# A change to a kernel

A Trainium2 kernel in raw Bass. Each change is traced through the code before it is run; then its result is given, and at the end why.

## The inputs

From the reference program:

~~~python
D_MODEL = 2048
BATCH = 1
SEQ = 256
DEPTH = 1
M_HEADS = 4
M_HEAD_DIM = 256
M_WIDTH = M_HEADS * M_HEAD_DIM
M_CHUNK = 64
M_CONV = 4
A_HEADS = 8
A_HEAD_DIM = 128
A_WIDTH = A_HEADS * A_HEAD_DIM
MOBA_BLOCK = 256
MOBA_TOPK = 3
Q_CHUNK = 16
REL_BUCKETS = 32
REL_MAX_DIST = 128
N_GROUPS = 4
EXP_PER_GROUP = 8
N_EXPERTS = N_GROUPS * EXP_PER_GROUP
TOP_K_IN_GROUP = 2
D_FF_EXPERT = 256
N_BRANCH = 2
RMS_EPS = 1e-6
LN_EPS = 1e-5
IN_COLS = 4 * M_WIDTH + 2 * M_HEADS + 3 * A_WIDTH + N_BRANCH * D_MODEL
kernel_name = 'hybrid_mlstm_moba_hmoe'
_drawn_inputs = setup_inputs
def setup_inputs(seed: int = 0) -> dict:
    key = jax.random.key(seed)
    ks = jax.random.split(key, 20)
    f32 = jnp.float32
    def nrm(k, shape, scale):
        return jax.random.normal(k, shape, f32) * scale
    i_bias = nrm(ks[4], (DEPTH, M_HEADS), 0.1)
    f_bias = jnp.linspace(3.0, 6.0, M_HEADS, dtype=f32)[None, :] + nrm(ks[5], (DEPTH, M_HEADS), 0.1)
    return {
        'x': nrm(ks[0], (BATCH, SEQ, D_MODEL), 1.0),
        'norm1_g': 1.0 + nrm(ks[1], (DEPTH, D_MODEL), 0.02),
        'w_in': nrm(ks[2], (DEPTH, D_MODEL, IN_COLS), D_MODEL ** -0.5),
        'conv_w': nrm(ks[3], (DEPTH, M_CONV, 2 * M_WIDTH), M_CONV ** -0.5),
        'if_bias': jnp.concatenate([i_bias, f_bias], axis=-1),
        'mnorm_g': 1.0 + nrm(ks[6], (DEPTH, M_WIDTH), 0.02),
        'w_branch_m': nrm(ks[7], (DEPTH, M_WIDTH, D_MODEL), M_WIDTH ** -0.5),
        'w_branch_a': nrm(ks[8], (DEPTH, A_WIDTH, D_MODEL), A_WIDTH ** -0.5),
        'w_out': nrm(ks[9], (DEPTH, D_MODEL, D_MODEL), D_MODEL ** -0.5),
        'rel_bias': nrm(ks[10], (REL_BUCKETS, A_HEADS), 0.5),
        'norm2_g': 1.0 + nrm(ks[11], (DEPTH, D_MODEL), 0.02),
        'w_grp': nrm(ks[12], (DEPTH, D_MODEL, N_GROUPS), D_MODEL ** -0.5),
        'b_grp': nrm(ks[13], (DEPTH, N_GROUPS), 0.01),
        'w_exp': nrm(ks[14], (DEPTH, D_MODEL, N_EXPERTS), D_MODEL ** -0.5),
        'b_exp': nrm(ks[15], (DEPTH, N_EXPERTS), 0.01),
        'w1': nrm(ks[16], (DEPTH, N_EXPERTS, D_MODEL, D_FF_EXPERT), D_MODEL ** -0.5),
        'w3': nrm(ks[17], (DEPTH, N_EXPERTS, D_MODEL, D_FF_EXPERT), D_MODEL ** -0.5),
        'w2': nrm(ks[18], (DEPTH, N_EXPERTS, D_FF_EXPERT, D_MODEL), D_FF_EXPERT ** -0.5),
        'final_g': 1.0 + nrm(ks[19], (D_MODEL,), 0.02),
    }
def setup_inputs(seed=0):
    import zlib
    import numpy as np
    out = dict(_drawn_inputs(seed))
    spreads = {}
    factors = {'mnorm_g': 3.285, 'b_grp': 4.928, 'b_exp': 11.581, 'final_g': 8.509, 'norm2_g': 2.76}
    for name, (base, spread) in spreads.items():
        noise = np.random.default_rng([zlib.crc32(name.encode()), seed]).standard_normal(out[name].shape)
        drawn = base * np.exp(spread * noise) if base else spread * noise
        out[name] = __import__('jax').numpy.asarray(drawn.astype(out[name].dtype))
    for name, factor in factors.items():
        out[name] = (out[name] * factor).astype(out[name].dtype)
    return out
~~~

## The kernel

This version passes the check below. Parts that the changes do not touch are left out, as marked.

~~~python
from contextlib import ExitStack, contextmanager
import numpy as np
import concourse.bass as bass
from concourse import mybir
F32 = mybir.dt.float32
F32R = mybir.dt.float32r
I32 = mybir.dt.int32
ALU = mybir.AluOpType
ACT = mybir.ActivationFunctionType
AX = mybir.AxisListType
ds = bass.ds
P = 128
T = 256
TT = T // P
D = 2048
DC = D // P
M_HEADS, M_DIM = 4, 256
# ... lines 18 to 22 left out
GROUPS, PER_GROUP = 4, 8
EXPERTS = GROUPS * PER_GROUP
# ... lines 25 to 27 left out
MASKED = -1e30
# ... lines 29 to 33 left out
UNIT = 256
# ... lines 35 to 47 left out
UNITS_OUT = D // UNIT
# ... lines 49 to 54 left out
UNITS = UNIT_OUT + UNITS_OUT
# ... lines 56 to 60 left out
N_PAIRS = EXPERTS // 2
# ... lines 62 to 74 left out
def first_unit(i, u):
    return isinstance(i, int) and i == 0 and u == 0
def last_unit(i, u):
    return isinstance(i, int) and i > 0 and u == 1
class Steps:
    def __init__(self, eng, sem):
        self.eng, self.sem, self.n, self.loops = eng, sem, 0, []
    def done(self, ins):
        ins.then_inc(self.sem, 1)
        self.n += 1
        value = self.n
        for i, per in self.loops:
            value = i * per + value
        self.eng.wait_ge(self.sem, value)
    @contextmanager
    def loop(self, start, end, per):
        entered = self.n
        with self.eng.Fori(start, end) as i:
# ... lines 93 to 97 left out
        self.n = entered + (end - start) * per
def layer(nc, x, norm1_g, w_in, conv_w, if_bias, mnorm_g, w_branch_m, w_branch_a, w_out, rel_bias,
          norm2_g, w_grp, b_grp, w_exp, b_exp, w1, w3, w2, final_g, onehot, out):
    ctx = ExitStack()
    with ctx:
        place = {"at": 2048, "end": 229 * 1000}
        def sb(name, shape, dt=F32, at=None):
# ... lines 105 to 108 left out
            assert where + size <= place["end"], (name, where + size)
            return nc.alloc_sbuf_tensor_at(name, shape, dt, offset=where)
        def sem(name):
            return ctx.enter_context(nc.semaphore(name))
        KB = 1024
# ... lines 114 to 132 left out
        AT_W2 = (place["end"] - 16 * KB) // 32 * 32
# ... lines 134 to 140 left out
        ident = sb("ident", [P, P])
        ones = sb("ones", [P, P])
        upto = sb("upto", [P, P])
        before = sb("before", [P, P])
# ... lines 145 to 148 left out
        stat = sb("stat", [P, 64])
# ... lines 150 to 165 left out
        AT_CONV = place["at"]
# ... lines 167 to 188 left out
        x2u = sb("x2u", [P, 2, TT, UNIT], at=AT_CONV + 12 * KB)
        x2T = sb("x2T", [P, 2, 2, T], at=AT_CONV + 16 * KB)
# ... lines 191 to 194 left out
        fold_r = sb("fold_r", [P, GROUPS + EXPERTS], at=AT_CONV + 6400)
        lgT = sb("lgT", [P, T], at=AT_CONV + 6656)
        place["at"] = AT_PHASE + 2 * KB + 256
        brt = sb("brt", [P, GROUPS + EXPERTS])
        sq2 = sb("sq2", [P, TT, UNITS_OUT])
        lr = sb("lr", [P, TT, GROUPS + EXPERTS])
        iota_e = sb("iota_e", [P, EXPERTS])
# ... lines 202 to 205 left out
        rt = sb("rt", [P, 5, TT, EXPERTS])
        sc = sb("sc", [P, 12, TT])
        table = sb("table", [P, 2, EXPERTS])
        oh = sb("oh", [P, TT, 2, EXPERTS])
        mk = sb("mk", [P, TT, EXPERTS], F32R)
        wt = sb("wt", [P, TT, EXPERTS])
        rank = sb("rank", [P, TT, EXPERTS])
# ... lines 213 to 215 left out
        pos = sb("pos", [P, TT, EXPERTS])
        starts = sb("starts", [P, EXPERTS, CHUNKS])
        starts_i = sb("starts_i", [1, EXPERTS, CHUNKS], I32)
# ... lines 219 to 221 left out
        rms_diag = sb("rms_diag", [P, TT, P])
# ... lines 223 to 240 left out
        ps = ctx.enter_context(nc.psum_tensor("ps", [P, 8, 512], F32))
        rev_dram = nc.dram_tensor("rev_dram", (A_HEADS, REV), F32, kind="Internal").ap()
        x_loaded = [sem("x_loaded_0"), sem("x_loaded_1")]
        par_loaded, late_loaded = sem("par_loaded"), sem("late_params_loaded")
        ident_ready, consts = sem("ident_ready"), sem("consts_ready")
        raw_loaded = [sem(f"raw_loaded{i}") for i in range(RAW)]
        rounded, split, used, acc_free = sem("rounded"), sem("split"), sem("used"), sem("acc_free")
        dve_s, pool_s = sem("dve_step"), sem("pool_step")
        squares, normed, turned, hi_ready, bank_free, first_rounded = (sem(n) for n in (
            "squares", "normed", "turned", "hi_ready", "bank_free", "first_weights_half_rounded"))
        param_turned, param_ready, wif_hi, wif_ready = (sem(n) for n in (
            "param_turned", "param_ready", "wif_hi", "wif_ready"))
        rev_summed, rev_ready, rev_stored, flip_loaded = (sem(n) for n in (
            "rev_summed", "rev_ready", "rev_stored", "bias_loaded"))
        conv_ready, conv_sig, first_tap, silu_done = (sem(n) for n in (
            "conv_ready", "conv_sigmoid", "first_tap", "silu_done"))
        if_products, if_copied, if_summed, absf_ready, expf_ready, onef_ready, lnf_ready, ls_ready, cum_summed, aa_ready = (
 sem(n) for n in ("if_products", "if_copied", "if_summed", "absf_ready", "expf_ready", "onef_ready", "lnf_ready",
                             "ls_ready", "cum_summed", "aa_ready"))
        aa_turned, aaT_ready, aa_spread, negM_ready, negM_turned, negMT_ready, mt_ready, expm_ready = (
            sem(n) for n in ("aa_turned", "aaT_ready", "aa_spread", "negM_ready", "negM_turned",
                             "negMT_ready", "mt_ready", "expm_ready"))
        o_ready, staged = sem("o_sigmoid_ready"), sem("staged")
        logits, scores, decay_arg, decay_exp = (sem(n) for n in (
            "logits_summed", "scores_summed", "decay_arg", "decay_exp"))
        negmax, prob_exp, prob_ready, scored_ready = (sem(n) for n in (
            "negmax_ready", "prob_exp", "prob_ready", "scored_ready"))
        prob_turned, num_summed, probT_ready, hm_ready, ha_summed, hm_turned, br_hi, br_lo = (
            sem(n) for n in ("prob_turned", "num_summed", "probT_ready", "hm_ready", "ha_summed",
                             "hm_turned", "branch_hi", "branch_lo"))
        root_go, root_done, gate_sig, y_sum, y_hi, y_ready = (sem(n) for n in (
            "root_go", "root_done", "gate_sigmoid", "y_sum", "y_hi", "y_ready"))
        x2_loaded, x2_ready, moe_par, iotas = (sem(n) for n in (
            "x2_loaded", "x2_ready", "expert_params_loaded", "iotas_ready"))
        squares2, x2_turned, x2T_ready, routed, wrt_ready = (sem(n) for n in (
            "squares2", "x2_turned", "x2T_ready", "router_summed", "router_weights_ready"))
        x2hi_ready, x2lo_ready = sem("x2hi_ready"), sem("x2lo_ready")
        lg_summed, lg_ready = sem("logits_by_expert_summed"), sem("logits_by_expert_copied")
        gexp_go, gexp_done, mk_ready, rank_summed, sel_ready, xg_summed, xg_act, xg_dve, tab_ready = (
            sem(n) for n in ("group_exp_go", "group_exp_done", "chosen_ready", "rank_summed",
                             "selection_ready", "gathered", "gathered_even", "gathered_odd",
                             "table_ready"))
        w13_loaded = [[sem(f"{w}_loaded_{h}") for h in ("first", "second")] for w in ("w1", "w3")]
        w2_loaded = [sem(f"w2_loaded{slot}") for slot in range(2)]
        w2_last = [sem(f"w2_last_piece{n}_loaded") for n in range(4)]
        w2_fourteenth = [sem(f"w2_pair14_piece{n}_loaded") for n in range(4)]
        xe_ready, h_parts, sg_ready, hid_ready, hid_turned, hidT_ready, y_summed, ys_ready = (
# ... lines 288 to 293 stand in the diff
        mix_ready, mix_turned, slots_ready, scattered, added, ys_rounded = (sem(n) for n in (
            "mix_ready", "mix_turned", "slots_ready", "scattered", "added", "ye_rounded"))
        fing_loaded, squares3, squares_total, out_stored, x2g_ready = (sem(n) for n in (
            "final_g_loaded", "squares3", "squares_total", "out_stored", "x2g_ready"))
        out_left = [sem("out_left_0"), sem("out_left_1")]
        out_right = [sem("out_right_0"), sem("out_right_1")]
        dve_x = sem("dve_expert_step")
        win_v = w_in.rearrange("(h k p) n -> p h k n", h=2, p=P)
        wout_v = w_out.rearrange("(h k p) n -> p h k n", h=2, p=P)
        wbm_v = w_branch_m.rearrange("(k p) n -> p k n", p=P)
        wba_v = w_branch_a.rearrange("(k p) n -> p k n", p=P)
        x_v = x.rearrange("(t p) d -> p t d", p=P)
        out_v = out.rearrange("(t p) d -> p t d", p=P)
        w1_v = w1.rearrange("e (p c) f -> p e c f", c=DC)
        w3_v = w3.rearrange("e (p c) f -> p e c f", c=DC)
        w2_v = w2.rearrange("e (p j) n -> p e j n", p=P)
        def group_place(g):
            return g % 4 // 2, g // 4 * 2 + g % 2
        def halves_sum(bank):
            return bank.rearrange("p (a n) -> p n a", a=2)
        tail_groups = [(0, 0), (1, 0), (0, 1), (1, 1), (0, 2), (1, 2), (0, 3), (1, 3)]
        tail_banks = (6, 7, 0, 1)
        LAST_COLUMNS = 5
        DVE_SQUARES = (0, 7)
        LAST = N_PAIRS - 1
        def gather_bank(c):
            return (c + 2) % 8 if c < 14 else c - 12
        def by_most(eng, experts):
            eng.wait_ge(tab_ready, 1)
# ... lines 323 to 329 left out
        def passes(eng, chunks, steps=None, per=0):
# ... lines 331 to 340 left out
        def _(sp):
# ... lines 342 to 379 left out
            with sp.Fori(1, UNITS_OUT // 2) as i:
# ... lines 381 to 386 left out
            def load_steps(b, e, w, first, end, loaded):
                sp.dma_start(w13[b][:, w, first:end], (w1_v, w3_v)[w][:, e, first:end]).then_inc(loaded, 16)
# ... lines 389 to 402 left out
            sp.wait_ge(x2lo_ready, UNITS_OUT)
# ... lines 404 to 468 left out
            def load_final_g(chunks):
                sp.wait_ge(xe_ready, EXPERTS * chunks)
# ... lines 471 to 473 left out
            for t, first, end, ready, count in ((1, 0, 1, out_left[1], 1), (1, 1, 2, out_left[1], 2), (0, 0, 2, out_left[0], 1),
                                                (1, 2, 4, out_right[1], 2), (0, 2, 4, out_right[0], 2)):
                cols = slice(first * quarter, end * quarter)
# ... lines 477 to 480 left out
        def _(pool):
# ... lines 482 to 485 left out
            steps.done(pool.memset(ident[:], 0.0))
            pool.affine_select(out=ident[:], in_=ident[:], compare_op=ALU.not_equal, fill=1.0, base=0,
# ... lines 488 to 498 left out
            choose(mask_ts, ALU.is_ge, MASKED, 0, [[-1, P]], 1)
            choose(mask_st, ALU.is_ge, MASKED, 0, [[1, P]], -1)
            choose(pick, ALU.not_equal, 1.0, 0, [[-1, M_HEADS], [0, P]], 1).then_inc(consts, 1)
            def root(col, n, turn):
                pool.wait_ge(root_go, turn)
                pool.tensor_tensor(stat[:, col:col + n], stat[:, col:col + n], power[:, 0:n], ALU.pow).then_inc(root_done, 1)
# ... lines 505 to 521 left out
            pool.wait_ge(x2_ready, UNITS_OUT + 1)
            pool.iota(iota_e[:], pattern=[[1, EXPERTS]], base=-SLOTS, channel_multiplier=0,
# ... lines 524 to 537 left out
        def _(act):
# ... lines 539 to 542 left out
            for t in range(TT):
                act.wait_ge(x_loaded[t], 16)
                act.activation(xsq[:, t, 0:D // 2], xin[:, t, 0:D // 2], ACT.Square,
                               accum_out=stat[:, t:t + 1]).then_inc(squares, 1)
            def round_half(q, turn, half):
# ... lines 548 to 550 left out
                act.activation(wsplit[:, q % 2, :, 0], wraw[:, q % RAW], ACT.Copy).then_inc(rounded, 1)
# ... lines 552 to 555 left out
            for g in range(DC // 2):
                if g == 0:
                    act.wait_ge(raw_loaded[0], 16)
                    act.activation(wsplit[:, 0, 0:HALF_K // 2, 0], wraw[:, 0, 0:HALF_K // 2], ACT.Copy).then_inc(first_rounded, 1)
                    act.activation(wsplit[:, 0, HALF_K // 2:, 0], wraw[:, 0, HALF_K // 2:], ACT.Copy).then_inc(rounded, 1)
# ... lines 561 to 564 left out
                for c in range(2):
                    act.activation(act_split[:, 2 * g + c, 0], ps[:, g, c * T:(c + 1) * T], ACT.Copy,
                                   scale=params[:, G1_ROW + 2 * g + c:G1_ROW + 2 * g + c + 1]).then_inc(hi_ready, 1)
# ... lines 568 to 573 left out
            def conv_pair(i):
                for u in range(2):
# ... lines 576 to 582 left out
                    for b in range(2):
                        last = act.activation(conv[:, u, b], pre[:, b, 0:T], ACT.Copy,
                                              scale=params[:, ds(i * 4 + (CONV_ROW + 2 * u + b), 1)])
# ... lines 586 to 589 left out
            act.activation(wif[:, :, 0], wif_raw[:], ACT.Copy).then_inc(wif_hi, 1)
# ... lines 591 to 597 left out
            act.activation(lsg[:], lsg[:], ACT.Exp, scale=-1.0).then_inc(expf_ready, 1)
# ... lines 599 to 610 left out
            act.activation(expm[:], expm[:], ACT.Exp, scale=-1.0).then_inc(expm_ready, 1)
            round_one(UNIT_VA, 5, UNITS_VA // 2 - 1)
            with act.Fori(0, M_HEADS) as i:
# ... lines 614 to 620 left out
                for a in range(2):
                    act.wait_ge(negmax, i * 2 + (a + 1))
                    act.activation(prob[:, a, 0:P], prob[:, a, 0:P], ACT.Exp,
                                   bias=stat[:, 8 + 2 * a:9 + 2 * a], accum_out=stat[:, 12 + 2 * a:13 + 2 * a])
                    act.activation(prob[:, a, P:REV], prob[:, a, P:REV], ACT.Exp,
                                   bias=stat[:, 9 + 2 * a:10 + 2 * a],
                                   accum_out=stat[:, 13 + 2 * a:14 + 2 * a]).then_inc(prob_exp, 1)
                for q in range(4, 8):
                    ahead(q)
                for a in range(2):
                    act.wait_ge(ha_summed, i * 2 + (a + 2))
                    act.activation(br_split[:, ds(i * 2 + (8 + a), 1), 0], ps[:, 4 + a, 0:T], ACT.Copy).then_inc(br_hi, 1)
                act.wait_ge(hm_turned, i + 2)
                for c in range(2):
                    act.activation(br_split[:, ds(i * 2 + c, 1), 0], ps[:, 6, c * T:(c + 1) * T], ACT.Copy,
                                   scale=params[:, ds(i * 2 + (MN_ROW + c), 1)]).then_inc(br_hi, 1)
# ... lines 637 to 643 left out
            def y_round(n):
                act.wait_ge(y_sum, n + 2)
                act.activation(act_split[:, ds(n * 2, 2), 0], bsum[:, 0], ACT.Copy).then_inc(y_hi, 1)
            def branch_pair(i):
                for u in range(2):
                    round_one(UNIT_BRANCH, 2 * u + 3, i)
                    if not first_unit(i, u):
                        y_round(i * 2 + (u - 1))
                    round_one(UNIT_BRANCH, 2 * u + 4, i)
            branch_pair(0)
            with act.Fori(1, UNITS_BRANCH // 2) as i:
                branch_pair(i)
            y_round(UNITS_BRANCH - 1)
            act.dma_start(wrt[:, :, 0:GROUPS], w_grp.rearrange("(c p) n -> p c n", p=P)).then_inc(moe_par, 16)
            act.dma_start(wrt[:, :, GROUPS:GROUPS + EXPERTS], w_exp.rearrange("(c p) n -> p c n", p=P)).then_inc(moe_par, 16)
            act.dma_start(brt[:, 0:GROUPS], b_grp.partition_broadcast(P)).then_inc(moe_par, 16)
            act.dma_start(brt[:, GROUPS:], b_exp.partition_broadcast(P)).then_inc(moe_par, 16)
            def x2T_copy(u, n):
                act.wait_ge(x2_turned, n + 1)
                act.activation(x2T[:, u], ps[:, u], ACT.Copy).then_inc(x2T_ready, 1)
            def out_unit(i, u, end=False):
                n = i * 2 + u
                cols = ds(i * (2 * UNIT) + u * UNIT, UNIT)
                if not (end and u == 1):
                    round_one(UNIT_OUT, 2 * u + 3, i)
                if not first_unit(i, u):
                    x2T_copy(1 - u, n - 1)
                if not end:
# ... lines 672 to 678 stand in the diff
                if not first_unit(i, u):
                    act.wait_ge(squares2, n)
                for t in range(TT):
                    last = act.activation(sqs[:, t], x2u[:, u, t], ACT.Square, accum_out=sq2[:, t, ds(n, 1)])
                last.then_inc(squares2, 1)
            for u in range(2):
                out_unit(0, u)
            with act.Fori(1, UNITS_OUT // 2 - 1) as i:
                for u in range(2):
# ... lines 688 to 693 stand in the diff
                                      accum_out=sc[:, 2, t:t + 1])
            last.then_inc(gexp_done, 1)
            act.wait_ge(gexp_go, 2)
            act.activation(sc[:, 6], sc[:, 5], ACT.Exp).then_inc(gexp_done, 1)
            for c in range(0, DC, 2):
                act.wait_ge(xg_summed, c + 1)
                act.activation(xg[:, c, 0:PAIRS], ps[:, gather_bank(c)], ACT.Copy, scale=g2T[:, c:c + 1]).then_inc(xg_act, 1)
            def silu_and_turn(s):
                act.wait_ge(h_parts, s * PARTS + 3)
                act.wait_ge(slots_ready, s + 2)
                act.wait_ge(hid_ready, s + 1)
                act.activation(sg[:], ps[:, 0, 0:FF], ACT.Sigmoid, scale=slot_rms[:, 0:1]).then_inc(sg_ready, 1)
                act.wait_ge(hid_turned, s + 2)
                act.wait_ge(y_summed, s * 4 + 1)
                act.activation(hidT[:].rearrange("p f n -> p (f n)"), ps[:, 1, 0:FC * P], ACT.Copy).then_inc(hidT_ready, 1)
                act.wait_ge(scattered, s * GROUPS_OUT + 1)
            def ys_round(s, n, end):
                act.wait_ge(y_summed, s * 4 + (end + 1))
                act.activation(ys_hi[:, n * 512:end * 512], ps[:, 2 + n:2 + end].rearrange("p a n -> p (a n)"),
                               ACT.Copy).then_inc(ys_rounded, 1)
            def experts(chunks):
                act.activation(spare[:], ident[:, 0:1], ACT.Sigmoid)
                act.wait_ge(x2_whole, TT)
                with act.Fori(0, N_PAIRS if chunks > 1 else LAST) as i:
                    with passes(act, chunks) as c:
                        s = i * chunks + c
                        silu_and_turn(s)
                        ys_round(s, 0, 2)
# ... lines 722 to 740 left out
            act.wait_ge(root_done, M_HEADS + 4)
            act.wait_ge(x2g_ready, LAST_COLUMNS)
            act.wait_ge(squares3, GROUPS_OUT)
            def scaled(t, cols):
                return act.activation(fin[:, t, cols], x2g[:, t, cols], ACT.Copy, scale=stat[:, 42 + t:43 + t])
# ... lines 746 to 748 left out
        def _(pe):
            pe.wait_ge(ident_ready, 1)
            for n in range(WARM):
                pe.matmul(ps[:, 6, 0:P], ident[:], ident[:], start=True, stop=True)
# ... lines 753 to 762 left out
            pe.transpose(ps[:, 7, P:P + PARAM_ROWS], param_rows[:], ident[0:PARAM_ROWS, 0:PARAM_ROWS]).then_inc(param_turned, 1)
# ... lines 764 to 848 left out
            for t in range(TT):
                last = pe.transpose(ps[0:M_HEADS, 6, t * P:(t + 1) * P], aa[:, t], ident[:])
# ... lines 851 to 859 left out
            for t in range(TT):
                last = pe.transpose(ps[0:M_HEADS, 7, t * P:(t + 1) * P], negM[:, t], ident[:])
            last.then_inc(negM_turned, 1)
            with pe.Fori(0, M_HEADS) as i:
# ... lines 864 to 881 left out
                for a in range(2):
                    pe.wait_ge(prob_ready, i * 2 + (a + 1))
                    for c in range(3):
                        last = pe.transpose(ps[:, 4 + a, c * P:(c + 1) * P], prob[:, a, c * P:(c + 1) * P], ident[:])
# ... lines 886 to 897 left out
                    pe.matmul(ps[:, 4 + a, 0:T], v_h[:, 0], probT[:, a, 0:T], start=True, stop=False)
                    pe.matmul(ps[:, 4 + a, P:T], v_h[:, 1], probT[:, a, T:REV], start=False, stop=True).then_inc(ha_summed, 1)
                pe.wait_ge(hm_ready, i + 1)
                for c in range(2):
                    for t in range(TT):
                        last = pe.transpose(ps[:, 6, c * T + t * P:c * T + (t + 1) * P], hm[:, t, c * P:(c + 1) * P], ident[:])
                last.then_inc(hm_turned, 1)
                gate_half(6)
                gate_half(7)
            pe.wait_ge(br_lo, M_HEADS + 1)
            def branch_pair(i):
                for q in range(PAIR_HALVES):
                    pe.wait_ge(split, i * PAIR_HALVES + (2 * UNIT_BRANCH + q + 1))
                    if q % 2 == 0:
                        pe.wait_ge(acc_free, i * 2 + (UNIT_BRANCH + q // 2 - 1))
                    w = wsplit[:, q % 2]
                    for b in range(2):
                        bank = ps[:, 4 * (1 - q // 2) + 2 * (q % 2) + b]
                        for k in range(HALF_K):
                            a = br_split[:, (q % 2) * HALF_K + k]
                            hi, lo = (w[:, k, part, b * P:(b + 1) * P] for part in range(2))
                            if last_unit(i, q // 2):
                                pe.matmul(bank[:, 0:T], hi, a[:, 0], start=k == 0, stop=False)
                                pe.matmul(bank[:, 0:T], hi, a[:, 1], start=False, stop=False)
                            else:
                                pe.matmul(bank, hi, a, start=k == 0, stop=False)
                            last = pe.matmul(bank[:, 0:T], lo, a[:, 0], start=False, stop=k == HALF_K - 1)
                    last.then_inc(used, 1)
            with pe.Fori(0, UNITS_BRANCH // 2 - 1) as i:
                branch_pair(i)
            branch_pair(UNITS_BRANCH // 2 - 1)
            n_r = GROUPS + EXPERTS
            def turn_x2(u, n):
                pe.wait_ge(x2_ready, n + 2)
                for c in range(2):
                    for t in range(TT):
                        last = pe.transpose(ps[:, u, c * T + t * P:c * T + (t + 1) * P],
                                            x2u[:, u, t, c * P:(c + 1) * P], ident[:])
                last.then_inc(x2_turned, 1)
# ... lines 937 to 942 stand in the diff
                return last
            def out_pair(i, end=False):
                for u in range(2):
                    kind = token_half_in_place if end and u == 1 else token_half
                    half(kind, 2 * u, i * PAIR_HALVES + (2 * UNIT_OUT + 2 * u), i * 2 + (UNIT_OUT + u), bank=4)
                    route(i - 1, u)
                    half(kind, 2 * u + 1, i * PAIR_HALVES + (2 * UNIT_OUT + 2 * u + 1), None, bank=4)
                    turn_x2(1 - u, i * 2 + (u - 1))
            pe.wait_ge(acc_free, UNIT_OUT - 1)
            pe.wait_ge(y_ready, UNITS_BRANCH // 2 + 1)
            for q in range(PAIR_HALVES):
                if q == 2:
                    pe.wait_ge(y_ready, UNITS_BRANCH + 1)
                u, rows_half = q % 2, q // 2
                pe.wait_ge(split, 2 * UNIT_OUT + q + 1)
                token_half([ps[:, 4 + 2 * u], ps[:, 5 + 2 * u]], q, rows_half == 0, rows_half == 1, rows_half)
            turn_x2(0, 0)
            pe.wait_ge(wrt_ready, 1)
            out_pair(1)
            with pe.Fori(2, UNITS_OUT // 2 - 1) as i:
                out_pair(i)
            out_pair(UNITS_OUT // 2 - 1, end=True)
# ... lines 965 to 972 stand in the diff
                pe.matmul(ps[:, 6, 0:P], ident[:], ident[:], start=True, stop=True)
            pe.wait_ge(mk_ready, 1)
            pe.matmul(ps[:, 1, 0:EXPERTS], before_r[:], mk[:, 0], start=True, stop=True)
            pe.matmul(ps[:, 1, EXPERTS:2 * EXPERTS], ones_r[:], mk[:, 0], start=True, stop=False)
            pe.matmul(ps[:, 1, EXPERTS:2 * EXPERTS], before_r[:], mk[:, 1], start=False, stop=True)
            for t in range(TT):
                last = pe.matmul(ps[:, 1, 2 * EXPERTS:3 * EXPERTS], ones_r[:], mk[:, t], start=t == 0, stop=t == TT - 1)
            last.then_inc(rank_summed, 1)
            pe.wait_ge(rms_diag_ready, 1)
            for t in range(TT):
                last = pe.matmul(ps[:, 0, t * P:(t + 1) * P], ones[:], rms_diag[:, t], start=True, stop=True)
            last.then_inc(rms_summed, 1)
            for n in range(WARM_SELECT):
                pe.matmul(ps[:, 6, 0:P], ident[:], ident[:], start=True, stop=True)
            pe.wait_ge(sel_ready, 1)
            pe.wait_ge(x2lo_ready, UNITS_OUT)
            parts = [part[:].rearrange("p t (q c) -> p t c q", c=DC) for part in (x2hi, x2lo)]
            def gather(c, t):
                for k, part in enumerate(parts):
                    last = pe.matmul(ps[:, gather_bank(c)], part[:, t, c], sel[:, t], start=t == 0 and k == 0,
                                     stop=t == TT - 1 and k == 1)
                if t == TT - 1:
                    last.then_inc(xg_summed, 1)
            for t in range(TT):
                pe.wait_ge(sel_ready, t + 1)
                for c in range(8):
                    if t == 0 and c == 6:
                        pe.wait_ge(rank_read, 1)
# ... lines 1001 to 1005 left out
            def turn_mix(s):
# ... lines 1007 to 1009 left out
                for t in range(TT):
                    last = pe.transpose(ps[:, 1, (FC + t) * P:(FC + t + 1) * P], mix[:, t], ident[:])
                last.then_inc(mix_turned, 1)
            def hidden(i, s, operands, between=((), (), (), ())):
# ... lines 1014 to 1017 left out
                for part in range(PARTS):
# ... lines 1019 to 1023 left out
                    second_halves = {0: 32, LAST - 1: 96, LAST: 128}.get(i, 64) if isinstance(i, int) else 64
                    quarters = 32 if w == 0 and not (isinstance(i, int) and i == 0) else 0
                    pe.wait_ge(w13_loaded[w][h], second_halves if h else i * 32 + (32 + quarters))
                    for k in range(h * PART_K, (h + 1) * PART_K):
                        if isinstance(i, int) and i == LAST and w == 1 and k == DC * 3 // 4:
# ... lines 1029 to 1032 left out
                        if isinstance(i, int) and i == 0 and part == 0 and k == DC // 4 - 1:
# ... lines 1034 to 1039 left out
            def turn(s):
# ... lines 1041 to 1043 left out
                for f in range(FC):
                    last = pe.transpose(ps[:, 1, f * P:(f + 1) * P], hid[:, f * P:(f + 1) * P], ident[:])
                last.then_inc(hid_turned, 1)
            def rows(load_no, s, slot, ns=range(4), pieces=None):
                pe.wait_ge(hidT_ready, s + 2)
                pe.wait_ge(ys_ready, s * 2 + 1)
                if pieces is None:
                    pieces_more = 96 if slot == 0 and not (isinstance(load_no, int) and load_no == 0) else 0
# ... lines 1052 to 1124 left out
        def _(dve):
# ... lines 1126 to 1136 left out
            def rms(col, out_col, n, turn):
                dve.tensor_scalar(stat[:, out_col:out_col + n], stat[:, col:col + n], 1.0 / D, RMS_EPS,
                                  ALU.mult, ALU.add).then_inc(root_go, 1)
                dve.wait_ge(root_done, turn)
            dve.memset(rev[:, 0:P], MASKED)
            dve.memset(pre[:, :, 0:CONV - 1], 0.0)
            def right_squares(t):
                dve.wait_ge(x_loaded[t], 16)
                steps.done(dve.scalar_tensor_tensor(xsq[:, t, D // 2:], xin[:, t, D // 2:], 1.0, xin[:, t, D // 2:],
                                                    ALU.mult, ALU.mult, accum_out=stat[:, 4 + t:5 + t]))
                dve.wait_ge(squares, t + 1)
                dve.scalar_tensor_tensor(stat[:, 2 + t:3 + t], stat[:, t:t + 1], D * RMS_EPS, stat[:, 4 + t:5 + t],
                                         ALU.add, ALU.add).then_inc(root_go, 1)
            def norm(t):
                dve.wait_ge(root_done, t + 1)
                dve.wait_ge(ident_ready, 1)
                dve.tensor_scalar(diag[:, t], ident[:], stat[:, 2 + t:3 + t], float(D) ** 0.5, ALU.mult,
                                  ALU.mult).then_inc(normed, 1)
            def first_split(first, end):
                return dve.tensor_tensor(wsplit[:, 0, first:end, 1], wraw[:, 0, first:end],
                                         wsplit[:, 0, first:end, 0].bitcast(F32), ALU.subtract)
# ... lines 1158 to 1221 left out
            dve.tensor_tensor(fold[:], ident[0:4 * M_HEADS, 0:2 * M_HEADS], ident[0:4 * M_HEADS, 2 * M_HEADS:4 * M_HEADS],
# ... lines 1223 to 1226 left out
            steps.done(dve.tensor_tensor(ifg[:], ps[:, 5, 0:TT * 2 * M_HEADS].rearrange("p (t n) -> p t n", t=TT),
                                         ifb[:].unsqueeze(1).to_broadcast([P, TT, 2 * M_HEADS]), ALU.add))
# ... lines 1229 to 1257 left out
            mask_2 = mask_ts[:].unsqueeze(1).to_broadcast([P, 2, P])
            for n in range(2):
# ... lines 1260 to 1265 left out
                steps.done(dve.tensor_reduce(stat[:, 50:52], rows[:, :, 0:P], AX.X, ALU.max))
                steps.done(dve.tensor_tensor(negM[:, 1, 2 * n:2 * n + 2], negM[:, 1, 2 * n:2 * n + 2], stat[:, 50:52], ALU.max))
# ... lines 1268 to 1276 left out
            with steps.loop(0, M_HEADS, 11) as i:
# ... lines 1278 to 1289 left out
                for a in range(2):
# ... lines 1291 to 1295 left out
                    dve.tensor_reduce(stat[:, 8 + 2 * a:9 + 2 * a], prob[:, a, 0:P], AX.X, ALU.max, negate=True)
                    dve.tensor_reduce(stat[:, 9 + 2 * a:10 + 2 * a], prob[:, a, P:REV], AX.X, ALU.max,
# ... lines 1298 to 1304 left out
                steps.done(dve.reciprocal(stat[:, 16:20], stat[:, 12:16]))
                for a in range(2):
                    dve.tensor_scalar(prob[:, a, 0:P], prob[:, a, 0:P], stat[:, 16 + 2 * a:17 + 2 * a], None, ALU.mult)
                    dve.tensor_scalar(prob[:, a, P:REV], prob[:, a, P:REV], stat[:, 17 + 2 * a:18 + 2 * a], None,
# ... lines 1309 to 1316 left out
                for t in range(TT):
                    last = dve.tensor_scalar(stat[:, 32 + t:33 + t], ps[:, 6 + t, M_DIM:M_DIM + 1], -1.0,
                                             expm[:, t, ds(i, 1)], ALU.mult, ALU.max)
                steps.done(last)
                for t in range(TT):
                    last = dve.tensor_tensor(stat[:, 32 + t:33 + t], stat[:, 32 + t:33 + t],
                                             ps[:, 6 + t, M_DIM:M_DIM + 1], ALU.max)
                steps.done(last)
                steps.done(dve.reciprocal(stat[:, 34:36], stat[:, 32:34]))
                for t in range(TT):
                    last = dve.tensor_scalar(hm[:, t], ps[:, 6 + t, 0:M_DIM], stat[:, 34 + t:35 + t], None, ALU.mult)
# ... lines 1328 to 1332 left out
                dve.tensor_tensor(stat[:, 52:54], bn[:, :, 1], bn[:, :, 4], ALU.subtract)
# ... lines 1334 to 1336 left out
                steps.done(dve.tensor_tensor(stat[:, 52:54], stat[:, 52:54], stat[:, 52:54], ALU.mult))
                dve.scalar_tensor_tensor(stat[:, 36:38], stat[:, 52:54], 0.25, mean_var[:, :, 1], ALU.mult,
                                         ALU.add).then_inc(root_go, 1)
                dve.wait_ge(root_done, i + 3)
                for t in range(TT):
                    last = dve.tensor_scalar(hm[:, t], hm[:, t], mean_var[:, t, 0:1], stat[:, 36 + t:37 + t],
# ... lines 1343 to 1396 left out
            n_r = GROUPS + EXPERTS
            def router_weights():
                dve.memset(wrt[:, :, n_r:], 0.0)
                dve.wait_ge(moe_par, 16 * 4)
                dve.tensor_tensor(wrt[:, :, 0:n_r], wrt[:, :, 0:n_r], params[:, G2_ROW:].unsqueeze(2).to_broadcast([P, DC, n_r]),
                                  ALU.mult).then_inc(wrt_ready, 1)
                dve.wait_ge(y_ready, UNITS_BRANCH + 1)
                dve.tensor_tensor(fold_r[:], ident[:, 0:n_r], ident[:, 64:64 + n_r], ALU.add)
# ... lines 1405 to 1407 left out
            def out_sums(i, u, then_split=None):
                n = i * 2 + u
                if isinstance(i, int) and i == 0:
# ... lines 1411 to 1418 left out
                if not (isinstance(i, int) and i == 0):
                    dve.wait_ge(x2T_ready, n - 1)
                dve.tensor_tensor(x2u[:, u], x2[:, :, ds(i * (2 * UNIT) + u * UNIT, UNIT)], osum[:],
                                  ALU.add).then_inc(x2_ready, 1)
            def x2_split(n, u, start):
                dve.wait_ge(x2hi_ready, n + 1)
                cols = ds(start, UNIT)
                dve.tensor_tensor(x2lo[:, :, cols], x2u[:, u], x2hi[:, :, cols].bitcast(F32),
                                  ALU.subtract).then_inc(x2lo_ready, 1)
            def out_pair(i):
                for u in range(2):
                    if isinstance(i, int):
                        split_one(UNIT_OUT, 2 * u + 3, i)
                        if u == 0:
                            router_weights()
                        split_one(UNIT_OUT, 2 * u + 4, i)
                        out_sums(i, u)
                    else:
                        out_sums(i, u, 2 * u + 3)
                        split_one(UNIT_OUT, 2 * u + 4, i)
                    if not first_unit(i, u):
                        x2_split(i * 2 + (u - 1), 1 - u, i * (2 * UNIT) + (u - 1) * UNIT)
            out_pair(0)
            with dve.Fori(1, UNITS_OUT // 2 - 1) as i:
                out_pair(i)
            split_half(3, HALVES - 1)
            out_sums(UNITS_OUT // 2 - 1, 0)
            x2_split(UNITS_OUT - 3, 1, D - 3 * UNIT)
            dve.wait_ge(squares2, UNITS_OUT - 1)
            x2_split(UNITS_OUT - 2, 0, D - 2 * UNIT)
            dve.wait_ge(x2T_ready, UNITS_OUT - 2)
            dve.wait_ge(x2lo_ready, UNITS_OUT - 2)
            dve.wait_ge(used, HALVES)
            for t in range(TT):
                last = dve.tensor_tensor(x2u[:, 1, t], ps[:, 6 + t, 0:UNIT], x2[:, t, D - UNIT:], ALU.add)
            last.then_inc(x2_ready, 1)
            dve.wait_ge(x2_ready, UNITS_OUT + 1)
            for t in range(TT):
# ... lines 1457 to 1477 stand in the diff
                last = dve.scalar_tensor_tensor(lr[:, t], ps[:, 3, t * 64:t * 64 + n_r], stat[:, 22 + t:23 + t], brt[:],
                                                ALU.mult, ALU.add)
# ... lines 1480 to 1504 stand in the diff
            steps.done(dve.tensor_tensor_scan(table[:, 1, 1:], ones[:, 0:EXPERTS - 1], ps[:, 1, 2 * EXPERTS:3 * EXPERTS - 1],
                                              0.0, ALU.mult, ALU.add))
            steps.done(dve.tensor_tensor(pos[:], ranks, table[:, 1:2].to_broadcast([P, TT, EXPERTS]), ALU.add))
            for k in range(2):
                last = dve.tensor_tensor(rt[:, k], oh[:, :, k], pos[:], ALU.mult)
            steps.done(last)
            steps.done(dve.tensor_reduce(stat[:, 44:48], rt[:, 0:2].rearrange("p k t e -> p (k t) e"), AX.X, ALU.add))
            for t in range(TT):
                dve.tensor_scalar(sel[:, t], iota_s[:], stat[:, 44 + t:45 + t], None, ALU.is_equal).then_inc(sel_first, 1)
                if t == 1:
                    dve.tensor_copy(rank[:], ranks)
                    dve.tensor_copy(table[:, 0], ps[:, 1, 2 * EXPERTS:3 * EXPERTS])
                    dve.wait_ge(rms_summed, 1)
                    dve.tensor_copy(rms_row[:], ps[:, 0, 0:T]).then_inc(rank_read, 1)
                dve.wait_ge(sel_first, t + 1)
                dve.scalar_tensor_tensor(sel[:, t], iota_s[:], stat[:, 46 + t:47 + t], sel[:, t].bitcast(F32),
                                         ALU.is_equal, ALU.add).then_inc(sel_ready, 1)
            dve.wait_ge(gexp_done, 2)
            steps.done(dve.tensor_scalar(sc[:, W_1], sc[:, E_EXP], 1.0, None, ALU.add))
            steps.done(dve.tensor_tensor(sc[:, W_1], sc[:, W_1], sc[:, GSUM], ALU.mult))
            steps.done(dve.reciprocal(sc[:, W_1], sc[:, W_1]))
            steps.done(dve.tensor_tensor(sc[:, W_2], sc[:, W_1], sc[:, E_EXP], ALU.mult))
            steps.done(dve.tensor_tensor(wt[:], oh[:, :, 0], by_token(W_1, EXPERTS), ALU.mult))
            steps.done(dve.tensor_tensor(rt[:, 3], oh[:, :, 1], by_token(W_2, EXPERTS), ALU.mult))
            dve.tensor_tensor(wt[:], wt[:], rt[:, 3], ALU.add)
            dve.tensor_reduce(stat[:, 35:36], table[:, 0], AX.X, ALU.max)
            for c in range(CHUNKS):
                last = dve.tensor_scalar(starts[:, :, c], table[:, 1], float(c * SLOTS), float(PAIRS), ALU.add, ALU.min)
            steps.done(last)
            dve.tensor_copy(starts_i[:], starts[0:1])
            dve.tensor_copy(most_i[:], stat[0:1, 35:36]).then_inc(tab_ready, 1)
# ... lines 1536 to 1539 left out
            def gathered(first, end):
                for c in range(first, end, 2):
                    dve.wait_ge(xg_summed, c + 1)
                    dve.tensor_scalar(xg[:, c, 0:PAIRS], ps[:, gather_bank(c)], g2T[:, c:c + 1], None, ALU.mult).then_inc(xg_dve, 1)
                dve.wait_ge(xg_act, end // 2)
                dve.wait_ge(xg_dve, end // 2)
# ... lines 1546 to 1553 left out
            def make_mix(i, c, s):
                dve.wait_ge(mix_turned, s + 1)
                dve.wait_ge(iotas, 2)
                for b in range(2):
                    for t in range(TT):
                        last = dve.tensor_scalar(mix[:, t, b * SLOTS:(b + 1) * SLOTS],
                                                 iota_c[:, ds(c, 1)].rearrange("p c s -> p (c s)"),
                                                 rank[:, t, ds(i * 2 + b, 1)], wt[:, t, ds(i * 2 + b, 1)],
                                                 ALU.is_equal, ALU.mult)
# ... lines 1563 to 1583 left out
            def ys_split_part(rounded_at, n, end):
                dve.wait_ge(ys_rounded, rounded_at)
                dve.tensor_tensor(ys_lo[n // 2][:, n % 2 * 512:(n % 2 + end - n) * 512],
                                  ps[:, 2 + n:2 + end].rearrange("p a n -> p (a n)"),
                                  ys_hi[:, n * 512:end * 512].bitcast(F32), ALU.subtract).then_inc(ys_ready, 1)
# ... lines 1589 to 1669 left out
            steps_f.done(dve.tensor_reduce(stat[:, 40:42], sq2[:, :, 0:4], AX.X, ALU.add))
# ... lines 1671 to 1673 left out
            for n in range(2):
                cols = slice(n * 512, (n + 1) * 512)
                dve.tensor_scalar(fin[:, 1, cols], x2g[:, 1, cols], stat[:, 43:44], None, ALU.mult).then_inc(out_left[1], 1)
            dve.wait_ge(x2_final, GROUPS_OUT)
            for t, n in ((1, 2), (1, 3), (0, 3)):
                cols = slice(n * 512, (n + 1) * 512)
                dve.scalar_tensor_tensor(fin[:, t, cols], x2[:, t, cols], stat[:, 42 + t:43 + t], fin_g[:, cols],
# ... lines 1681 to 1700 left out
~~~

## The check

Each version is built for the chip and then run in the instruction-level simulator with its race detector on. The run must end, and the outputs must be finite and agree with the reference within bounds. A version can fail by a data race, a semaphore race, a deadlock, NaN or inf, wrong values, a read of memory that it has not written, or a refusal by the build. The simulator fills memory that was never written with NaN and refuses most reads of bytes that still belong to an earlier tile. The race detector takes semaphore waits and drains, with what follows from them, as order. Queue order serves between TensorE's matmuls and transposes, except in the row-tile case below; on another engine it does not order a compute instruction's write after an earlier compute instruction's read, whatever the distance. It also counts as data races, when nothing orders them, two engines on one PSUM bank and 32-partition quadrant, reads included; two matmuls from different row tiles of one tiling mode into one bank and quadrant; and two Pool instructions in which different Q7 cores both read or both write the same 16 partitions, the cores being counted from each operand's start partition. A wait on an engine's compute instruction covers its earlier compute instructions. Most reads of SBUF or PSUM bytes last written under another tensor's name are refused, padding included.

## Change 1, to the kernel above

~~~diff
--- before.py
+++ after.py
@@ -288,6 +288,7 @@
             sem(n) for n in ("xe_ready", "hidden_parts", "hidden_sigmoid", "hid_ready", "hid_turned",
                              "hidT_ready", "ye_summed", "ye_ready"))
         first_quarter = sem("first_quarter_of_w1_used")
+        lg_right, x2T_right = sem("logits_right_copied"), sem("last_x2T_right_copied")
         rms_diag_ready, rms_summed, rank_read, x2_whole, x2_final, sel_first, w3_last = (sem(n) for n in (
             "rms_diag_ready", "rms_row_summed", "ranks_and_rms_row_read", "x2_whole", "x2_final", "first_choice_marked",
             "w3_last_quarter_loaded"))
@@ -672,7 +673,8 @@
                     round_one(UNIT_OUT, 2 * u + 4, i)
                 act.wait_ge(x2_ready, n + 2)
                 if end and u == 1:
-                    x2T_copy(u, n)
+                    act.wait_ge(x2_turned, n + 1)
+                    act.activation(x2T[:, u, 0], ps[:, u, 0:T], ACT.Copy).then_inc(x2T_ready, 1)
                 act.activation(x2hi[:, :, cols], x2u[:, u], ACT.Copy).then_inc(x2hi_ready, 1)
                 if end and u == 1:
                     return
@@ -688,6 +690,12 @@
                     out_unit(i, u)
             out_unit(UNITS_OUT // 2 - 1, 0, end=True)
             out_unit(UNITS_OUT // 2 - 1, 1, end=True)
+            act.wait_ge(lg_summed, 1)
+            act.activation(lgT[:, P:T], ps[:, 2, P:T], ACT.Copy).then_inc(lg_right, 1)
+            act.wait_ge(root_done, M_HEADS + 3)
+            for t in range(TT):
+                last = act.activation(rms_diag[:, t], ident[:], ACT.Copy, scale=stat[:, 22 + t:23 + t])
+            last.then_inc(rms_diag_ready, 1)
             act.wait_ge(gexp_go, 1)
             for t in range(TT):
                 last = act.activation(rt[:, 4, t, 0:GROUPS], lr[:, t, 0:GROUPS], ACT.Exp, bias=sc[:, 1, t:t + 1],
@@ -937,6 +945,8 @@
             def route(i, u):
                 pe.wait_ge(x2T_ready, i * 2 + (u + 1))
                 for c in range(2):
+                    if c == 1 and u == 1 and isinstance(i, int) and i == UNITS_OUT // 2 - 1:
+                        pe.wait_ge(x2T_right, 1)
                     last = pe.matmul(ps[c * 64:(c + 1) * 64, 2, 0:T],
                                      wrt[:, ds(i * 4 + (2 * u + c), 1)].rearrange("p c n -> p (c n)"), x2T[:, u, c],
                                      start=first_unit(i, u), stop=i == UNITS_OUT // 2 - 1 and u == 1)
@@ -965,8 +975,8 @@
             turn_x2(1, UNITS_OUT - 1)
             route(UNITS_OUT // 2 - 1, 0)
             route(UNITS_OUT // 2 - 1, 1).then_inc(lg_summed, 1)
-            pe.wait_ge(lg_ready, 1)
-            for t in range(TT):
+            for t in range(TT):
+                pe.wait_ge((lg_ready, lg_right)[t], 1)
                 last = pe.matmul(ps[:, 3, t * 64:t * 64 + n_r], lgT[:, t * P:(t + 1) * P], fold_r[:], start=True, stop=True)
             last.then_inc(routed, 1)
             for n in range(WARM_ROUTE):
@@ -1457,21 +1467,22 @@
                 last = dve.scalar_tensor_tensor(sqs[:, t], x2u[:, 1, t], 1.0, x2u[:, 1, t], ALU.mult, ALU.mult,
                                                 accum_out=sq2[:, t, UNITS_OUT - 1:])
             steps.done(last)
+            dve.wait_ge(x2_turned, UNITS_OUT)
+            dve.tensor_copy(x2T[:, 1, 1], ps[:, 1, T:2 * T]).then_inc(x2T_right, 1)
             steps.done(dve.tensor_reduce(stat[:, 20:22], sq2[:], AX.X, ALU.add))
             rms(20, 22, TT, M_HEADS + 3)
             GMAX, GNEG, GSUM, EMAX, E2MAX, E_DIFF, E_EXP, FIRST, W_1, W_2 = range(10)
             def by_token(row, n):
                 return sc[:, row].unsqueeze(2).to_broadcast([P, TT, n])
-            def first_of(chosen, values, top, n):
-                iota_n = iota_e[:, 0:n].unsqueeze(1).to_broadcast([P, TT, n])
+            def first_of(values, top, n):
                 for t in range(TT):
                     last = dve.scalar_tensor_tensor(rt[:, 1, t, 0:n], values[:, t], sc[:, top, t:t + 1], iota_e[:, 0:n],
                                                     ALU.is_ge, ALU.mult)
                 steps.done(last)
                 steps.done(dve.tensor_reduce(sc[:, FIRST], rt[:, 1, :, 0:n], AX.X, ALU.min))
-                steps.done(dve.tensor_tensor(chosen, iota_n, by_token(FIRST, n), ALU.is_equal))
+            iota_32 = iota_e[:].unsqueeze(1).to_broadcast([P, TT, EXPERTS])
             dve.wait_ge(lg_summed, 1)
-            dve.tensor_copy(lgT[:], ps[:, 2, 0:T]).then_inc(lg_ready, 1)
+            dve.tensor_copy(lgT[:, 0:P], ps[:, 2, 0:P]).then_inc(lg_ready, 1)
             dve.wait_ge(routed, 1)
             dve.wait_ge(iotas, 1)
             for t in range(TT):
@@ -1480,25 +1491,29 @@
             steps.done(last)
             g_log, e_log = lr[:, :, 0:GROUPS], lr[:, :, GROUPS:]
             steps.done(dve.tensor_reduce(sc[:, GMAX], g_log, AX.X, ALU.max))
-            first_of(rt[:, 2, :, 0:GROUPS], g_log, GMAX, GROUPS)
-            steps.done(dve.tensor_scalar(rt[:, 2, :, 0:GROUPS], rt[:, 2, :, 0:GROUPS], -MASKED, MASKED, ALU.mult, ALU.add))
+            first_of(g_log, GMAX, GROUPS)
+            for t in range(TT):
+                last = dve.tensor_scalar(rt[:, 2, t, 0:GROUPS], iota_e[:, 0:GROUPS], sc[:, FIRST, t:t + 1], MASKED,
+                                         ALU.not_equal, ALU.mult)
+            steps.done(last)
             for t in range(TT):
                 last = dve.tensor_tensor(rt[:, 0, t].rearrange("p (g e) -> p g e", g=GROUPS),
                                          e_log[:, t].rearrange("p (g e) -> p g e", g=GROUPS),
                                          rt[:, 2, t, 0:GROUPS].unsqueeze(2).to_broadcast([P, GROUPS, PER_GROUP]), ALU.add)
             steps.done(last)
             steps.done(dve.tensor_reduce(sc[:, EMAX], rt[:, 0], AX.X, ALU.max))
-            dve.tensor_scalar(sc[:, GNEG], sc[:, GMAX], -1.0, None, ALU.mult).then_inc(gexp_go, 1)
-            first_of(oh[:, :, 0], rt[:, 0], EMAX, EXPERTS)
+            first_of(rt[:, 0], EMAX, EXPERTS)
+            steps.done(dve.tensor_tensor(oh[:, :, 0], iota_32, by_token(FIRST, EXPERTS), ALU.is_equal))
             steps.done(dve.scalar_tensor_tensor(rt[:, 0], oh[:, :, 0], 2 * MASKED, rt[:, 0], ALU.mult, ALU.add))
             steps.done(dve.tensor_reduce(sc[:, E2MAX], rt[:, 0], AX.X, ALU.max))
+            first_of(rt[:, 0], E2MAX, EXPERTS)
+            for t in range(TT):
+                last = dve.scalar_tensor_tensor(mk[:, t], iota_e[:], sc[:, FIRST, t:t + 1], oh[:, t, 0], ALU.is_equal, ALU.add)
+            last.then_inc(mk_ready, 1)
+            dve.tensor_tensor(oh[:, :, 1], iota_32, by_token(FIRST, EXPERTS), ALU.is_equal)
+            dve.tensor_scalar(sc[:, GNEG], sc[:, GMAX], -1.0, None, ALU.mult).then_inc(gexp_go, 1)
             dve.tensor_tensor(sc[:, E_DIFF], sc[:, E2MAX], sc[:, EMAX], ALU.subtract).then_inc(gexp_go, 1)
-            first_of(oh[:, :, 1], rt[:, 0], E2MAX, EXPERTS)
-            dve.tensor_tensor(mk[:], oh[:, :, 0], oh[:, :, 1], ALU.add).then_inc(mk_ready, 1)
             x2_split(UNITS_OUT - 1, 1, D - UNIT)
-            for t in range(TT):
-                last = dve.tensor_scalar(rms_diag[:, t], ident[:], stat[:, 22 + t:23 + t], None, ALU.mult)
-            last.then_inc(rms_diag_ready, 1)
             dve.memset(table[:, 1, 0:1], 0.0)
             dve.wait_ge(rank_summed, 1)
             ranks = ps[:, 1, 0:2 * EXPERTS].rearrange("p (t e) -> p t e", t=TT)
~~~

### Trace

1. Hunks in order.
- Hunk 1: new semaphores `lg_right`, `x2T_right`.
- Hunk 2 (ACT): for the last unit (i = 3, u = 1, n = 7) the whole-bank `x2T_copy` becomes a copy of `ps[:, 1, 0:T]` into `x2T[:, 1, 0]`, after `x2_turned >= 8`.
- Hunk 3 (ACT): copy of `ps[:, 2, P:T]` into `lgT[:, P:T]` after `lg_summed`, incrementing `lg_right`; the `rms_diag` writes move here, after `root_done >= 7`.
- Hunk 4 (PE `route`): the c = 1 matmul of the last unit waits `x2T_right >= 1`.
- Hunk 5 (PE): the fold matmul into bank 3 waits `lg_ready` for t = 0 and `lg_right` for t = 1.
- Hunk 6 (DVE): copy of `ps[:, 1, T:2 * T]` into `x2T[:, 1, 1]` after `x2_turned >= 8`; `first_of` loses its last step; the `lgT` copy shrinks to `0:P`.
- Hunk 7 (DVE): routing rewritten on `rt`, `oh`, `mk`, `sc`; both `gexp_go` increments move later; the `rms_diag` writes leave.

2. Constants. D = 2048, UNIT = 256, so `UNITS_OUT` = 8. T = 256, TT = 2. `ps` is [128, 8, 512] fp32, so `ps[:, k]` is one 2 KiB bank and columns 0:256 and 256:512 lie in the same bank.

3. Count of `x2_turned`. PE calls `turn_x2(0, 0)` (count 1), then per pair `turn_x2(1 - u, i * 2 + (u - 1))`: i = 1 gives n = 1, 2; i = 2 gives n = 3, 4; i = 3 gives n = 5, 6. The final `turn_x2(1, UNITS_OUT - 1)` is n = 7, count 8, and it writes all 512 columns of bank 1 on 128 partitions. ACT waits `n + 1` = 8, DVE waits `UNITS_OUT` = 8. Both readers therefore follow the PE write.

4. Are the two readers of bank 1 ordered against each other?
- ACT: `act.wait_ge(x2_ready, n + 2)` (9), `act.wait_ge(x2_turned, n + 1)`, then `act.activation(x2T[:, u, 0], ps[:, u, 0:T], ACT.Copy)`.
- DVE: the `x2_ready` increment to 9, its own squares step, `dve.wait_ge(x2_turned, UNITS_OUT)`, then `dve.tensor_copy(x2T[:, 1, 1], ps[:, 1, T:2 * T])`.
- DVE's printed waits on ACT before its copy are `squares2 >= 7`, `x2hi_ready >= 7` and `x2T_ready >= 6`. The ACT half copy is increment 8 of `x2T_ready` and comes before `x2hi_ready` 8, so none of these waits reaches it.
- Through PE: count 8 of `x2_turned` is produced before either copy can start, so it carries no order between them.
- In the other direction, `x2T_right` is waited on only by PE, and `x2_ready` 9 is raised by a DVE instruction earlier than the copy.
- The Trainium skill, page "PSUM — Partial Sum Buffer", states that two engines on one bank and quadrant collide, a ScalarE read against a VectorE read included, and that disjoint columns of the bank do not help. Both copies span 128 partitions, so all four quadrants are shared. The check counts this pair as a data race. One semaphore value releases both engines with nothing between them: a race on bank 1 on every schedule.

5. Bank 2 shows the same shape. The last `route` matmul raises `lg_summed` to 1. ACT then reads `ps[:, 2, P:T]` and DVE reads `ps[:, 2, 0:P]`, each after `wait_ge(lg_summed, 1)` only. DVE's `rms` waits on Pool's `root_done`, which follows `root_go` from DVE and not ACT's copy. ACT's wait on `root_done` stands after its copy. `lg_ready` and `lg_right` are consumed by PE alone. This is a second unordered pair, met later than bank 1.

6. Deadlock through the new waits? PE order: `turn_x2(1, 7)`, `route(3, 0)` waits `x2T_ready >= 7` (ACT's `x2T_copy(0, 6)`, needing `x2_turned` 7), `route(3, 1)` waits 8 and then `x2T_right`. DVE raises `x2T_right` after `x2_turned` 8, which PE has already issued. `lg_right` needs only `lg_summed`. ACT's `root_done >= 7` follows DVE's `rms(20, 22, TT, M_HEADS + 3)`, which precedes DVE's `lg_summed` wait. PE's `rms_diag_ready` wait follows `mk_ready`, and ACT raises it before waiting on `gexp_go`. No cycle forms. The guard in hunk 4 is false inside `out_pair(3)`, where `route(i - 1, u)` has i = 2.

7. Does DVE's write of `x2T[:, 1, 1]` overtake the previous reader? That reader is `route(2, 1)` in `out_pair(3)`, issued on PE before `turn_x2(1, 7)`. A wait on a PE compute instruction covers earlier compute ones, so `x2_turned >= 8` closes it. It also covers ACT's earlier write of that slot (n = 5), which `route(2, 1)` awaited as `x2T_ready >= 6`.

8. `rms_diag` on ACT. `stat[:, 22:24]` is written by DVE in `rms`, raised to a power by Pool with `root_done` 7, and ACT waits for 7 before using it as an fp32 `scale` pointer. PE reads after `rms_diag_ready`. Which earlier users share those SBUF bytes depends on layout lines that are left out.

9. Routing values. `iota_e` has base `-SLOTS`; `first_of` multiplies the `is_ge` mask by it and takes the minimum into `sc[:, FIRST]`. The new group mask is `(iota != FIRST) * MASKED`: 0 on the chosen group and -1e30 elsewhere, equal to the old `chosen * 1e30 - 1e30`. `mk[:, t]` = `(iota == FIRST) + oh[:, t, 0]` equals the old sum. Each overwrite of `sc[:, FIRST]` follows a `steps.done` on its last reader.

10. Unwaited neighbours on DVE. The write of `oh[:, :, 1]` has no step of its own; its first reader is the `rt[:, k]` product, after `steps.done` on the scan, which covers it. `GNEG` and `E_DIFF` read rows closed by earlier steps.

11. `gexp_go` now has two increments from adjacent DVE instructions. ACT waits 1, then 2. Both come from one engine, and the check takes a wait on an engine's compute instruction to cover its earlier compute ones. Whether the detector would object to value 1 is not settled by the printed lines, and this point lies after step 4 in any case.

12. Weighing. The new operands are fp32 PSUM reads into SBUF on ACT and DVE, with nothing for the build to refuse, and two added semaphores are small growth. The first fault met is the pair of step 4, ACT and DVE reading bank 1 after `x2_turned` 8 with no order between them; step 5 repeats it on bank 2. Both are certain from the printed waits. The forecast is a data race by PSUM bank conflict.

Verdict before the run: it fails with a data race (chance of passing: 3 in 100).

### Result

The version failed with a data race.

~~~text
PsumBankConflict: PSUM bank conflict (core 0): DVE READ(ps) and the earlier Activation READ(ps) both use PSUM bank 1, partitions 0-31, and nothing orders them: the earlier instruction is Activation instruction #257 and engine DVE is only synchronized with Activation instructions through #255.
Prior Instruction I-1694 : ACT Activation wait:S[x2_turned]>=8 out=[dt.float32@x2T_116_set+512:[[1024, 128], [1, 256]]] in=[dt.float32@ps_set+512:[[4096, 128], [1, 256]], 0, 1, 0] func=ActivationFunctionType.Copy  update:S[x2T_ready]++1
Current Instruction I-7497 : DVE TensorCopy wait:S[x2_turned]>=8 out=[dt.float32@x2T_116_set+768:[[1024, 128], [1, 256]]] in=[dt.float32@ps_set+768:[[4096, 128], [1, 256]]]  update:S[last_x2T_right_copied]++1
~~~

## Trying a fix

Step 4 found this fault: Activation reads bank 1 columns 0:256 (#257), DVE columns 256:512, both released by `x2_turned` 8, while DVE has followed ACT only through #255. Step 5 gives the same slip on bank 2. Dividing each copy by partition, two quadrants per engine, keeps both engines working together; a wait would put them in turn.

~~~diff
--- before.py
+++ after.py
@@ -675,5 +675,5 @@
                 if end and u == 1:
                     act.wait_ge(x2_turned, n + 1)
-                    act.activation(x2T[:, u, 0], ps[:, u, 0:T], ACT.Copy).then_inc(x2T_ready, 1)
+                    act.activation(x2T[0:P // 2, u], ps[0:P // 2, u], ACT.Copy).then_inc(x2T_ready, 1)
                 act.activation(x2hi[:, :, cols], x2u[:, u], ACT.Copy).then_inc(x2hi_ready, 1)
                 if end and u == 1:
@@ -692,5 +692,5 @@
             out_unit(UNITS_OUT // 2 - 1, 1, end=True)
             act.wait_ge(lg_summed, 1)
-            act.activation(lgT[:, P:T], ps[:, 2, P:T], ACT.Copy).then_inc(lg_right, 1)
+            act.activation(lgT[P // 2:P, :], ps[P // 2:P, 2, 0:T], ACT.Copy).then_inc(lg_right, 1)
             act.wait_ge(root_done, M_HEADS + 3)
             for t in range(TT):
@@ -945,7 +945,7 @@
             def route(i, u):
                 pe.wait_ge(x2T_ready, i * 2 + (u + 1))
+                if u == 1 and isinstance(i, int) and i == UNITS_OUT // 2 - 1:
+                    pe.wait_ge(x2T_right, 1)
                 for c in range(2):
-                    if c == 1 and u == 1 and isinstance(i, int) and i == UNITS_OUT // 2 - 1:
-                        pe.wait_ge(x2T_right, 1)
                     last = pe.matmul(ps[c * 64:(c + 1) * 64, 2, 0:T],
                                      wrt[:, ds(i * 4 + (2 * u + c), 1)].rearrange("p c n -> p (c n)"), x2T[:, u, c],
@@ -976,6 +976,7 @@
             route(UNITS_OUT // 2 - 1, 0)
             route(UNITS_OUT // 2 - 1, 1).then_inc(lg_summed, 1)
-            for t in range(TT):
-                pe.wait_ge((lg_ready, lg_right)[t], 1)
+            pe.wait_ge(lg_ready, 1)
+            pe.wait_ge(lg_right, 1)
+            for t in range(TT):
                 last = pe.matmul(ps[:, 3, t * 64:t * 64 + n_r], lgT[:, t * P:(t + 1) * P], fold_r[:], start=True, stop=True)
             last.then_inc(routed, 1)
@@ -1469,5 +1470,5 @@
             steps.done(last)
             dve.wait_ge(x2_turned, UNITS_OUT)
-            dve.tensor_copy(x2T[:, 1, 1], ps[:, 1, T:2 * T]).then_inc(x2T_right, 1)
+            dve.tensor_copy(x2T[P // 2:P, 1].rearrange("p c n -> p (c n)"), ps[P // 2:P, 1]).then_inc(x2T_right, 1)
             steps.done(dve.tensor_reduce(stat[:, 20:22], sq2[:], AX.X, ALU.add))
             rms(20, 22, TT, M_HEADS + 3)
@@ -1483,5 +1484,5 @@
             iota_32 = iota_e[:].unsqueeze(1).to_broadcast([P, TT, EXPERTS])
             dve.wait_ge(lg_summed, 1)
-            dve.tensor_copy(lgT[:, 0:P], ps[:, 2, 0:P]).then_inc(lg_ready, 1)
+            dve.tensor_copy(lgT[0:P // 2, :], ps[0:P // 2, 2, 0:T]).then_inc(lg_ready, 1)
             dve.wait_ge(routed, 1)
             dve.wait_ge(iotas, 1)
~~~

Each engine now reads partitions 0-63 or 64-127 of banks 1 and 2, so no quadrant is shared. Every `route` and fold matmul contracts over all 128 partitions, hence PE waits for both copies before the first matmul of each group. No semaphore count changes and no wait cycle appears. The remaining risk is a fault the first one hid, most likely with the earlier users of the bytes of `rms_diag`, now written by ACT, since layout lines are left out. Chance of passing: 82 in 100.

The patched version passed the check.

The run confirms that one engine per quadrant removes the conflict on bank 1, and bank 2 passes in the same run; the edits for the two banks were not tested apart (not run on a chip). The patch cures the fault and keeps both engines copying. It gives up the early start by halves: the c = 0 `route` matmul and the t = 0 fold matmul now wait for both copies. The forecast's worry about `rms_diag` rested on left-out lines; the check found no fault there.

## Why change 1 failed

The rule comes from the Trainium skill, page "PSUM — Partial Sum Buffer": two engines on one bank and quadrant collide, read against read and on disjoint columns too, while different quadrants of one bank may be accessed together. Before the change, ACT's `x2T_copy` alone read bank 1 here, and DVE's `lgT` copy alone read bank 2.

By that page, a chip raises `PSUM_COLLISION` and mostly returns wrong data when the reads overlap in time (not run).

The trace in hindsight. Steps 4 and 5 decided it. Step 5's race on bank 2 was never reported on its own, since the run stopped at bank 1; the patched version mends both. Step 8 rested on left-out lines for earlier users of the `rms_diag` bytes, and step 9 took `iota_e` to be negative from the unprinted `SLOTS`. The patched version keeps the routing rewrite, the ACT `rms_diag` writes and the adjacent `gexp_go` increments, and it passed, which settles the doubts of steps 8, 9 and 11 for the checker only.

To carry over. When a PSUM copy is split between ScalarE and VectorE, map each part to its bank (512 fp32 columns each) and its 32-partition quadrants. Parts in one bank and quadrant need order between the two readers (semaphore waits or drains, with what follows from them), or else separate banks or a split by quadrant in which each consumer waits for every part it reads; a shared wait on the producer does not order them.
